# A change to a kernel

A Trainium2 kernel in raw Bass. Each change is traced through the code before it is run; then its result is given, and at the end why.

## The inputs

From the reference program:

~~~python
D_MODEL = 1024
BATCH = 1
SEQ = 512
DEPTH = 1
GRID_W = 64
CTX_LEN = 256
D_HYENA = 512
HYENA_ORDER = 2
FILTER_EMB = 33
FILTER_WIDTH = 64
FILTER_TARGET = 1e-2
FAST_DECAY_PCT = 0.3
SLOW_DECAY_PCT = 1.5
N_HEADS = 4
HEAD_DIM = 64
D_ATTN = N_HEADS * 2 * HEAD_DIM
ROPE_BASE = 10000.0
Q_BLOCK = 128
D_FF = ((8 * D_MODEL + 3 * 256 - 1) // (3 * 256)) * 256
EPS = 1e-6
OFF_Q = (HYENA_ORDER + 1) * D_HYENA
OFF_K = OFF_Q + D_ATTN
OFF_V = OFF_K + D_ATTN
OFF_G = OFF_V + D_ATTN
N_COLS = OFF_G + 2 * D_MODEL
DEPTH_2 = 2
N_MIXERS = 2
CHUNK = 128
GMLP_WIDTH = 2 * D_MODEL
GMLP_GROUPS = 8
GMLP_GROUP_DIM = GMLP_WIDTH // GMLP_GROUPS
FOX_HEAD_DIM = 64
FOX_HEADS = D_MODEL // FOX_HEAD_DIM
FOX_WIDTH = FOX_HEADS * FOX_HEAD_DIM
D_FF_2 = 4 * D_MODEL
N_GMLP = (DEPTH_2 + 1) // 2
N_FOX = DEPTH_2 // 2
RMS_EPS = 1e-6
LN_EPS = 1e-5
_drawn_inputs = setup_inputs
def setup_inputs(seed=0):
    out = dict(first_inputs(seed))
    for name, value in second_inputs(seed + 1).items():
        if name != "x":
            out[name + "_2"] = value
    return out
def setup_inputs(seed=0):
    import zlib
    import numpy as np
    out = dict(_drawn_inputs(seed))
    spreads = {}
    factors = {'g_mix_post': 2.955,
     'g_ffn_post': 3.081,
     'hy_conv_b': 8.0,
     'hy_f_b1': 3.416,
     'hy_f_b2': 2.826,
     'hy_f_freq': 8.0,
     'lambda_q1': 8.0,
     'lambda_k1': 8.0,
     'lambda_q2': 3.493,
     'att_subln_g': 4.174,
     'gmlp_ln_g_2': 7.426,
     'gmlp_ln_b_2': 7.322,
     'fox_q_g_2': 8.0,
     'fox_k_g_2': 8.0,
     'mix_norm_g_2': 3.221}
    for name, (base, spread) in spreads.items():
        noise = np.random.default_rng([zlib.crc32(name.encode()), seed]).standard_normal(out[name].shape)
        drawn = base * np.exp(spread * noise) if base else spread * noise
        out[name] = __import__('jax').numpy.asarray(drawn.astype(out[name].dtype))
    for name, factor in factors.items():
        out[name] = (out[name] * factor).astype(out[name].dtype)
    return out
~~~

## The kernel

This version passes the check below. Parts that the changes do not touch are left out, as marked.

~~~python
import math
from contextlib import ExitStack
import concourse.bass as bass
from concourse import mybir
F32 = mybir.dt.float32
F32R = mybir.dt.float32r
ALU = mybir.AluOpType
ACT = mybir.ActivationFunctionType
AX = mybir.AxisListType
P = 128
D = 1024
KD = D // P
L = 512
NT = L // P
# ... lines 15 to 19 left out
HC = HY // P
FF = 2816
FC = FF // P
# ... lines 23 to 34 left out
TB, CB = {}, {}
_t, _c = 0, RING
for _n, _nt, _nc in PHASES:
    TB[_n], CB[_n] = _t, _c
# ... lines 39 to 49 left out
NORMS = ["mix_pre", "ctx", "mix_post", "ffn_pre", "ffn_post", "g_mix", "mlp0", "fox", "mlp1"]
def build(nc, a):
    ctx = ExitStack()
    with ctx:
        def sb(name, shape, dt=F32):
            return ctx.enter_context(nc.sbuf_tensor(name, shape, dt))
        def sem(name):
            return ctx.enter_context(nc.semaphore(name))
        def overlay(start, specs):
            with ExitStack() as s:
                if start:
                    s.enter_context(nc.sbuf_tensor(f"gap_{specs[0][0]}", [P, start // 4], F32))
                return [s.enter_context(nc.sbuf_tensor(n, sh, dt)) for n, sh, dt in specs]
        KB = 1024
# ... lines 64 to 70 left out
        ones_d = sb("ones_d", [P, P])
# ... lines 72 to 81 left out
        sq = [work[:, i, :] for i in range(2)]
        tmp = [work[:, 2 + i, :] for i in range(2)]
        std = sb("std", [P, L])
        ssq = sb("ssq", [P, L])
        rstd = sb("rstd", [P, L])
        cvec = work[:].rearrange("p (w a) n -> p w (a n)", w=2)
        HB = 0
        BIG = 32 * KB
        hh, hl = overlay(HB, [("h_hi", [P, KD, L], F32R), ("h_lo", [P, KD, L], F32R)])
        fE, fO = overlay(HB, [("filt_e", [P, NT, 2 * HY], F32), ("filt_o", [P, NT, 2 * HY], F32)])
        (ff_out,) = overlay(HB, [("ff_out", [P, KD, L], F32)])
        (ghi,) = overlay(HB, [("gate_hi", [P, 16, L], F32R)])
        Gr0, Gs0, Gr1, Gs1 = overlay(BIG, [(n, [P, NT, HY], F32) for n in ("gr0", "gs0", "gr1", "gs1")])
        Gr, Gs = [Gr0, Gr1], [Gs0, Gs1]
        C0, S0, dec, fw3, zT, fw1, fw2, hd, targ, tn, fab = overlay(BIG + 32 * KB, [
# ... lines 97 to 99 left out
        hb, prod = overlay(BIG + 83 * KB, [("hbias", [1, 2, HY], F32), ("ada_prod", [P, D], F32)])
        (xsq,) = overlay(BIG, [("x_sq_pool", [P, L], F32)])
        Cm, Sm, n0, n1, x2T, uT, pad0, pad1 = overlay(BIG + 32 * KB, [
# ... lines 103 to 106 left out
        (pw,) = overlay(BIG + 72 * KB, [("pointwise", [P, 2, 4, L], F32)])
        zhi, zlo, ohi, olo = overlay(BIG, [("z_hi", [P, HC, L], F32R), ("z_lo", [P, HC, L], F32R),
                                           ("o_hi", [P, HC, L], F32R), ("o_lo", [P, HC, L], F32R)])
        hch, hcl, qT, kT, vN, cxT, cosT, sinT, qe, r1, r2 = overlay(BIG + 16 * KB, [
# ... lines 111 to 113 left out
            ("r1", [P, L], F32), ("r2", [P, L], F32)])
        pp, aT = overlay(BIG + 64 * KB, [("pp", [P, 2, 2, NKEY], F32), ("aT", [P, KT, L], F32)])
        mxh, mxl, sgm, mt = overlay(BIG + 32 * KB, [("mixed_hi", [P, KD, L], F32R), ("mixed_lo", [P, KD, L], F32R),
                                              ("sgm", [P, 2, 2, L], F32), ("mt", [P, 2, 2, L], F32)])
        (mo,) = overlay(BIG, [("mix_out", [P, KD, L], F32)])
        hidh, hidl, sil = overlay(BIG, [("hid_hi", [P, FC, L], F32R), ("hid_lo", [P, FC, L], F32R),
                                        ("silu", [P, 2, L], F32)])
        vT, guT, wsT, bsb, vn, gt, mean, lrs = overlay(BIG, [
            ("g_v", [P, 16, L], F32), ("g_u", [P, 16, L], F32), ("wsT", [P, 8, P], F32), ("bsb", [P, 8, P], F32),
# ... lines 123 to 133 stand in the diff
        acc, aux = bank[0:4], bank[4:8]
        with ExitStack() as s:
            sc0, sc1, trT = (s.enter_context(nc.psum_tensor(n, [P, 2 * L], F32)) for n in ("scores0", "scores1", "weightsT"))
        scores = [sc0, sc1]
        w_landed = [sem(f"w_landed{i}") for i in range(RING)]
        w_hi, w_lo, w_used, ada_used, c_free = (sem(n) for n in ("w_hi", "w_lo", "w_used", "ada_used", "c_free"))
        d_cols, d_filt, d_dft, d_att, d_x, d_ws, d_wf, d_c, d_out, d_filt2 = (sem(n) for n in (
            "d_cols", "d_filt", "d_dft", "d_att", "d_x", "d_ws", "d_wf", "d_c", "d_out", "d_filt2"))
        d_cvec = sem("d_cvec")
        consts, c_silu, ada_ready, lam_prod, lam_mm, lam_exp, lam_ready = (sem(n) for n in (
            "consts", "c_silu", "ada_ready", "lam_prod", "lam_mm", "lam_exp", "lam_ready"))
        f_mm, f_arg, f_sin, f_ab, f_eo, g_mm, g_used, f_dve, f_dec = (sem(n) for n in (
            "f_mm", "f_arg", "f_sin", "f_ab", "f_eo", "g_mm", "g_used", "f_dve", "f_dec"))
        nm_sq, nm_sum, nm_std, nm_rstd, nm_tmp, h_hi, h_lo, x_new = (sem(n) for n in (
            "nm_sq", "nm_sum", "nm_std", "nm_rstd", "nm_tmp", "h_hi_s", "h_lo_s", "x_new"))
        nm_ssq, nm_dsq, nm_used, x_squared = (sem(n) for n in ("nm_ssq", "nm_dsq", "nm_used", "x_squared"))
        hy_pad, hy_conv, hy_tr, hy_nat = (sem(n) for n in ("hy_pad", "hy_conv", "hy_tr", "hy_nat"))
        hy_u, hy_pw, hy_y, hy_inv, hy_yd, hy_z, hy_zhi, hy_zlo = (sem(n) for n in (
            "hy_u", "hy_pw", "hy_y", "hy_inv", "hy_yd", "hy_z", "hy_zhi", "hy_zlo"))
        v_step = sem("v_step")
        x_sg, x_g1, x_gl, x_ln, log_done = (sem(n) for n in ("x_sg", "x_g1", "x_gl", "x_ln", "log_done"))
        d_crow = [sem(f"d_crow{i}") for i in range(2)]
        kv_ev, q_rot, q_done, v_tr, v_nat = (sem(n) for n in (
            "kv_ev", "q_rot", "q_done", "v_tr", "v_nat"))
        a_s, a_mx, a_p, a_cm, a_tr, a_ev, a_o, a_sq, a_ss, a_std, a_tmp, a_hi, a_lo, a_ch = (sem(n) for n in (
            "a_s", "a_mx", "a_p", "a_cm", "a_tr", "a_ev", "a_o", "a_sq", "a_ss", "a_std", "a_tmp", "a_hi", "a_lo", "a_ch"))
        m_sg, m_t, m_sum, m_hi, m_lo = (sem(n) for n in ("m_sg", "m_t", "m_sum", "m_hi", "m_lo"))
        o_ev = sem("o_ev")
        s_silu, s_prod, s_hi, s_lo, f_ev = (sem(n) for n in ("s_silu", "s_prod", "s_hi", "s_lo", "f_ev"))
# ... lines 163 to 172 stand in the diff
        def col(name, k=0, n=1, rows=P):
            return cols[0:rows, COLS[name] + k:COLS[name] + k + n]
        ACOL = {"mix_pre": 0, "ctx": 8, "mix_post": 16, "ffn_pre": 24, "ffn_post": 32}
        def adac(part, k, which=0):
            m = (part * KD + k) * 2 + which
            return ada[:, m:m + 1]
        def norm_of(name):
            if name == "ctx":
                return cxT, (lambda k: acol[:, 8 + k:9 + k]), (lambda k: adac(0, k, 1)), hch, hcl, CTX
            if name == "mix_pre":
                return xT, (lambda k: acol[:, k:k + 1]), (lambda k: adac(0, k)), hh, hl, L
            if name == "ffn_pre":
                return xT, (lambda k: acol[:, 24 + k:25 + k]), (lambda k: adac(3, k)), hh, hl, L
# ... lines 186 to 189 left out
            g, o = {"g_mix": ("mixn", 0), "mlp0": ("mlpn", 0), "fox": ("mixn", 8), "mlp1": ("mlpn", 8)}[name]
            return xT, (lambda k: col(g, o + k)), (lambda k: zcol[:, 0:1]), hh, hl, L
        def fox_steps(engine, step):
            step(0, None, None, 0)
            step(1, 0, None, 1)
            with engine.Fori(0, 3) as j:
# ... lines 196 to 205 left out
        PRE = [n for n in NORMS if n not in ("mix_post", "ffn_post")]
        block = ctx.enter_context(nc.Block())
        @block.sync
        def _(sp):
# ... lines 210 to 221 left out
            with sp.Fori(1, ADA_T // RING) as i:
                for s in range(RING):
                    sp.wait_ge(ada_used, i * RING + (s - RING + 1))
                    sp.dma_start(raw[s][:], a["w"][bass.ds(i * RING + s, 1)].rearrange("o p k n -> p (o k) n")).then_inc(w_landed[s], 16)
# ... lines 226 to 228 left out
            with sp.Fori(1, TILES // RING) as i:
                for s in range(RING):
                    sp.wait_ge(w_lo, i * RING + (s - RING + 1))
                    sp.dma_start(raw[s][:], a["w"][bass.ds(i * RING + (s + ADA_T), 1)].rearrange("o p k n -> p (o k) n")).then_inc(w_landed[s], 16)
        @block.gpsimd
        def _(g):
# ... lines 235 to 246 left out
            for k in range(KD):
                if k == 0:
                    g.tensor_tensor(ssq[:], xT[:, 0, :], xT[:, 0, :], ALU.mult).then_inc(nm_ssq, 1)
# ... lines 250 to 253 left out
                g.tensor_tensor(ssq[:], ssq[:], xsq[:], ALU.add).then_inc(nm_ssq, 1)
            with g.Fori(0, TB["g_in"] // RING) as i:
                for s in range(RING):
                    g.wait_ge(w_hi, i * RING + (s + 1))
                    g.tensor_tensor(wlo[s][:], raw[s][:], whi[s][:].bitcast(F32), ALU.subtract).then_inc(w_lo, 1)
# ... lines 259 to 261 left out
            with g.Fori(TB["g_in"] // RING, TILES // RING) as i:
                for s in range(RING):
                    g.wait_ge(w_hi, i * RING + (s + 1))
                    g.tensor_tensor(wlo[s][:], raw[s][:], whi[s][:].bitcast(F32), ALU.subtract).then_inc(w_lo, 1)
        @block.scalar
        def _(act):
# ... lines 268 to 272 left out
            def one(ap):
                return ap.rearrange("p (o n) -> p o n", o=1)
# ... lines 275 to 285 left out
            def roots_table():
                act.preload_act_table_set("natural_log_exp_and_others")
            def norm_act(name):
# ... lines 289 to 299 left out
                bank_ = acc[3] if name == "mix_pre" else aux[3]
# ... lines 301 to 339 left out
            for c in range(8):
                act.wait_ge(hy_tr, c + 1)
                dst = n0 if c < 4 else n1
                A(dst[:, :, (c % 4) * P:(c % 4 + 1) * P], aux[c % 2][:].rearrange("p (t n) -> p t n", t=NT), ACT.Copy).then_inc(hy_nat, 1)
            for c in range(HC):
                act.wait_ge(hy_z, c + 1)
                A(zhi[:, c, :], tmp[c % 2][:], ACT.Copy).then_inc(hy_zhi, 1)
# ... lines 347 to 350 left out
            def v_natural(h):
                act.wait_ge(v_tr, h + 1)
                A(vN[:, h, 0:4, :], aux[2][:].rearrange("p (t n) -> p t n", t=4), ACT.Copy)
                A(vN[:, h, 4:6, :], aux[3][:, 0:CTX].rearrange("p (t n) -> p t n", t=2), ACT.Copy).then_inc(v_nat, 1)
            for u in range(12):
# ... lines 356 to 362 left out
                A(qe[:, u % 2, 0:L], acc[t % 4][:], ACT.Copy).then_inc(c_free, 1)
# ... lines 364 to 367 left out
                if u >= 4:
                    A(kT[:, u - 4, L:NKEY] if u < 8 else qe[:, u % 2, L:NKEY], aux[u % 2][:, 0:CTX], ACT.Copy).then_inc(kv_ev, 1)
# ... lines 370 to 372 left out
            for n in range(ATT_STEPS + 4):
# ... lines 374 to 381 left out
                if 2 <= n < ATT_STEPS + 2:
# ... lines 383 to 387 left out
                    A(aT[:, 4:6, qi * P:(qi + 1) * P], trT[:, L:NKEY].rearrange("p (t n) -> p t n", t=2), ACT.Copy).then_inc(a_ev, 1)
                if n > NT:
                    h = (n - 2) // NT - 1
                    if n % NT == 2:
                        act.wait_ge(a_o, h + 1)
                        A(sq[0][:], aux[2][:], ACT.Square).then_inc(a_sq, 1)
# ... lines 394 to 396 left out
                    if n % NT == 0 and h >= 0:
                        act.wait_ge(a_tmp, h + 1)
                        A(ohi[:, h, :], tmp[0][:], ACT.Copy).then_inc(a_hi, 1)
            act.wait_ge(a_tmp, HEADS)
            A(ohi[:, HEADS - 1, :], tmp[0][:], ACT.Copy).then_inc(a_hi, 1)
            act.preload_act_table(ACT.Sigmoid)
            with act.Fori(0, 2) as i:
                for jj in range(4):
# ... lines 405 to 410 left out
                    A(sgm[:, jj % 2, 1, :], acc[1][:], ACT.Sigmoid).then_inc(m_sg, 1)
                    hi_split(t + 4, (3 * jj + 4) % RING)
                    act.wait_ge(m_sum, i * 4 + (jj + 1))
                    A(mxh[:, bass.ds(i * 4 + jj, 1), :], one(mt[:, jj % 2, 0, :]), ACT.Copy).then_inc(m_hi, 1)
# ... lines 415 to 421 left out
            act.preload_act_table(ACT.Silu)
            with act.Fori(0, FC // 2) as i:
                for s in range(RING):
                    v = i * RING + (TB["gateup"] + s)
# ... lines 426 to 430 left out
                    else:
                        act.wait_ge(c_free, i * RING + (CB["gateup"] + s + 1))
                        A(hidh[:, bass.ds(i * 2 + p, 1), :], one(tmp[p][:]), ACT.Copy).then_inc(s_hi, 1)
            roots_table()
            for v in range(TB["down"], TB["down"] + 24):
                hi_split(v + 2, (v + 2) % RING)
            norm_act("ffn_post")
            act.dma_start(wsT[:], a["ws"]).then_inc(d_ws, 16)
            act.dma_start(bsb[:], a["bs"]).then_inc(d_ws, 16)
            norm_act("g_mix")
            norm_apply_act("g_mix")
            act.preload_act_table(ACT.Gelu_apprx_tanh)
            with act.Fori(0, 4) as i:
                for s in range(RING):
                    v = i * RING + (TB["g_in"] + s)
# ... lines 446 to 470 stand in the diff
                    act.wait_ge(gsp, c - 1)
                A(vn[:, c % 2, :], aux[c % 2][:], ACT.Copy).then_inc(gvn, 1)
                if c >= 1:
                    act.wait_ge(gtm, c)
                    A(ghi[:, c - 1, :], gt[:, (c - 1) % 2, 1, :], ACT.Copy).then_inc(ghis, 1)
            act.wait_ge(gtm, 16)
            A(ghi[:, 15, :], gt[:, 1, 1, :], ACT.Copy).then_inc(ghis, 1)
            for v in range(TB["g_out"], TB["g_out"] + 16):
                hi_split(v + 2, (v + 2) % RING)
            def mlp_up(i, base, nbase):
                for s in range(RING):
# ... lines 482 to 484 left out
                    A(sq[s % 2][:], acc[s][:], ACT.Relu).then_inc(c_free, 1)
                    act.wait_ge(m_rsq, i * RING + (nbase + s + 1))
                    A(mh[:, bass.ds(i * 4 + s, 1), :], tmp[s % 2][:].rearrange("p (o n) -> p o n", o=1), ACT.Copy).then_inc(m_rhi, 1)
            def mlp(layer, last):
                for half in range(2):
                    n = layer * 2 + half
                    with act.Fori(0, 4) as i:
                        mlp_up(i, TB[f"up{layer}{'ab'[half]}"], n * 16)
                    b = TB[f"dn{layer}{'ab'[half]}"]
# ... lines 494 to 505 stand in the diff
            A(lf[:, 1, :], lf[:, 0, :], ACT.Abs).then_inc(x_lf, 1)
            act.wait_ge(x_lf, 2)
            A(lf[:, 2, :], lf[:, 1, :], ACT.Exp, scale=-1.0).then_inc(x_lf, 1)
            act.wait_ge(x_lf, 3)
            A(lf[:, 1, :], lf[:, 2, :], ACT.Ln, bias=ones[0:16, 0:1]).then_inc(x_lf, 1)
            act.wait_ge(x_c, 2)
            act.dma_start(a["scratch"][0], cpos[:]).then_inc(d_c, 16)
            act.dma_start(a["scratch"][1], cneg[:]).then_inc(d_c, 16)
            act.wait_ge(d_c, 32)
            act.wait_ge(x_ini, 2)
            def fox_act(g, a_, b_, par):
                if g is not None:
                    v0 = g * RING + TB["fox"]
                    for e in range(2):
                        act.dma_start(qa[65:66, par, e, :], a["scratch"][0, one_of(g * 2 + e), :]).then_inc(d_crow[par], 16)
                        act.dma_start(ka[64:65, par, e, :], a["scratch"][1, one_of(g * 2 + e), :]).then_inc(d_crow[par], 16)
                def weights_out(pair, n):
                    e, qi = n // 4, n % 4
                    act.wait_ge(x_pt, pair * 8 + (n + 1))
                    A(fpT[:, e, 0:qi + 1, qi * P:(qi + 1) * P], aux[2][:, 0:(qi + 1) * P].rearrange("p (t n) -> p t n", n=P), ACT.Copy).then_inc(x_pe, 1)
                for n in range(8):
                    if g is not None:
                        if n in (2, 4):
                            s = n // 2 - 1
                            act.wait_ge(w_used, v0 + (s + 1))
                            A(fsq[:, s, :], acc[s][:], ACT.Square).then_inc(x_sq, 1)
                        if n == 6:
                            act.wait_ge(w_used, v0 + 3)
                            A(fvT[:], acc[2][:], ACT.Copy).then_inc(x_vt, 1)
                        if n == 7:
                            act.wait_ge(x_vtr, g + 1)
                            A(fvn[:, par, :, :], aux[3][:].rearrange("p (t n) -> p t n", t=NT), ACT.Copy).then_inc(x_vn, 1)
                        if n % 2 == 0:
                            hi_split(v0 + (n // 2 + 2), (n // 2 + 2) % RING)
                    if a_ is not None:
# ... lines 541 to 547 left out
                        if n == 1:
                            act.wait_ge(x_g1, a_ + 1)
                            A(fsg[:, 1 - par, :], fsg[:, 1 - par, :], ACT.Ln).then_inc(x_gl, 1)
                        if n == 2:
                            act.wait_ge(x_gl, a_ + 1)
                            A(fsg[:, 1 - par, :], fsg[:, 1 - par, :], ACT.Exp, scale=-1.0).then_inc(x_sg, 1)
                    if b_ is not None:
                        if n == 0:
                            weights_out(b_, 7)
                        if n == 3:
                            act.wait_ge(x_og, b_ * 2 + 2)
                            A(foh[:, one_of(b_), :], one(fog[:]), ACT.Copy).then_inc(x_hi, 1)
                    if g is not None and n in (4, 5):
# ... lines 561 to 563 left out
                        A(r, (aux[3], acc[3])[s][:], ACT.Ln, bias=epsc[:, 0:1]).then_inc(x_ln, 1)
                        act.wait_ge(x_ln, g * 2 + (s + 1))
                        A(r, r, ACT.Exp, scale=-0.5).then_inc(x_std, 1)
                if g is not None:
                    act.wait_ge(w_used, v0 + 4)
                    A(fsg[:, par, :], acc[3][:], ACT.Exp, scale=-1.0).then_inc(x_gt, 1)
            def one_of(index):
                return bass.ds(index, 1)
            fox_steps(act, fox_act)
            for v in range(TB["fox_out"], TB["fox_out"] + 8):
                hi_split(v + 2, (v + 2) % RING)
            norm_act("mlp1")
            norm_apply_act("mlp1")
            mlp(1, True)
            for k in range(KD):
                act.wait_ge(c_free, CB["dn1b"] + k + 1)
                act.dma_start(a["out"][:, k, :], xT[:, k, :]).then_inc(d_out, 16)
            act.wait_ge(d_out, 16 * KD)
# ... lines 582 to 593 stand in the diff
                if last:
                    m1.then_inc(w_used, 1)
            def chunks(t, n0, n1):
                return [t[:, k, :] for k in range(n0, n1)]
            def norm_pe(name):
                W = norm_of(name)[5]
                if name in AFTER_POST:
                    m = AFTER_POST.index(name)
                    for k in range(KD):
                        pe.wait_ge(nm_sq, m * KD + k + 1)
                        mm(aux[3][:], ones_d[:], sq[k % 2][:], start=k == 0, stop=k == KD - 1).then_inc(nm_used, 1)
                else:
                    pe.wait_ge(nm_ssq, (SUMMED.index(name) + 1) * KD)
                    bank_ = acc[3] if name == "mix_pre" else aux[3]
                    mm(bank_[:, 0:W], ones_d[:], ssq[:, 0:W], start=True, stop=True).then_inc(nm_sum, 1)
            def first_tiles(v, norm):
                n = PRE.index(norm)
                pe.wait_ge(w_lo, v + 2)
                for k in range(KD):
                    pe.wait_ge(h_lo, n * KD + k + 1)
                    for s in range(2):
                        mm(acc[s][:], whi[s][:, k, :], hh[:, k, :], start=k == 0, stop=False)
                        mm(acc[s][:], whi[s][:, k, :], hl[:, k, :], start=False, stop=False)
                        m1 = mm(acc[s][:], wlo[s][:, k, :], hh[:, k, :], start=False, stop=k == KD - 1)
                        if k == KD - 1:
                            m1.then_inc(w_used, 1)
            def first_group(name, norm):
                pe.wait_ge(c_free, CB[name])
                first_tiles(TB[name], norm)
                for s in range(2, 4):
                    tile(TB[name] + s, s, acc[s][:], *H)
            H = (chunks(hh, 0, KD), chunks(hl, 0, KD))
            pe.wait_ge(d_filt, 48)
            mm(aux[0][0:64, :], fw1[:], zT[:], start=True, stop=True).then_inc(f_mm, 1)
            pe.wait_ge(consts, 2)
            pe.wait_ge(lam_prod, 1)
            mm(acc[1][:, 0:2], ones[0:64, :], small[0:64, 4:6], start=True, stop=True).then_inc(lam_mm, 1)
            pe.wait_ge(f_sin, 1)
            mm(aux[1][0:64, :], fw2[:], hd[0:64, :], start=True, stop=True).then_inc(f_mm, 1)
# ... lines 633 to 667 left out
            pe.wait_ge(c_free, CB["qkv"])
# ... lines 669 to 687 left out
            def rotate(u):
                pe.wait_ge(c_free, CB["qkv"] + u + 1)
                if u:
                    pe.wait_ge(q_done, u)
                mm(aux[2][:], rot[:], qe[:, u % 2, 0:L], start=True, stop=True).then_inc(q_rot, 1)
            def v_transposes(h):
                pe.wait_ge(c_free, CB["qkv"] + h + 9)
# ... lines 695 to 703 left out
            for u in range(12):
# ... lines 705 to 707 left out
                if u == 4:
                    pe.wait_ge(h_lo, 2 * KD)
# ... lines 710 to 726 left out
            pe.wait_ge(c_free, CB["mix"])
# ... lines 728 to 730 left out
            for n in range(ATT_STEPS + 4):
                if n < ATT_STEPS:
                    h, qi = n // NT, n % NT
                    for m in range(2):
# ... lines 735 to 737 left out
                        mm(scores[m][:, 0:L], qT[r, h, qi * P:(qi + 1) * P], kT[r, h, 0:L], start=True, stop=True)
                        mm(scores[m][:, L:NKEY], qT[r, h, qi * P:(qi + 1) * P], kT[r, h, L:NKEY], start=True, stop=True).then_inc(a_s, 1)
# ... lines 740 to 747 left out
                if n > NT and n % NT in (1, 2):
# ... lines 749 to 751 left out
                    half = n % NT - 1
                    for t in range(3 * half, 3 * half + 3):
                        m1 = mm(aux[2][:], vN[:, h, t, :], aT[:, t, :], start=t == 0, stop=t == KT - 1)
                    if half:
                        m1.then_inc(a_o, 1)
                if n > NT and n % NT == 3:
                    pe.wait_ge(a_sq, h + 1)
                    mm(aux[3][:], ones_hd[:], sq[0][:], start=True, stop=True).then_inc(a_ss, 1)
            pe.wait_ge(a_p, 2 * ATT_STEPS)
            with pe.Fori(0, 2) as i:
# ... lines 762 to 812 stand in the diff
            def spatial(c):
                pe.wait_ge(gvn, c + 1)
                if c >= 4:
                    pe.wait_ge(gta, c - 3)
                for t in range(NT):
                    m1 = mm(acc[c % 4][:, t * P:(t + 1) * P], vn[:, c % 2, t * P:(t + 1) * P], wsT[:, c // 2, :], start=True, stop=True)
                m1.then_inc(gsp, 1)
            for c in range(16):
                pe.wait_ge(gv, c + 1)
                if c >= 2:
                    pe.wait_ge(gvn, c - 1)
                for t in range(NT):
                    m1 = nc.tensor.transpose(aux[c % 2][:, t * P:(t + 1) * P], vT[:, c, t * P:(t + 1) * P], ident[:])
                m1.then_inc(gtr, 1)
                if c:
# ... lines 828 to 863 stand in the diff
            def fox_pe(g, a_, b_, par):
                ap_ = 1 - par
                def half(n):
                    s, part = n // 2, n % 2
                    if part == 0 and a_ is not None:
                        freed, count = ((x_qk, g * 2 - 1), (x_qk, g * 2), (x_vt, g), (x_gt, g))[s]
                        pe.wait_ge(freed, count)
                    if n == 6:
                        pe.wait_ge(x_std, g * 2 + 2)
                    tile(g * RING + (TB["fox"] + s), s, acc[s][:], chunks(hh, 4 * part, 4 * part + 4), chunks(hl, 4 * part, 4 * part + 4),
                         blocks=4, first_block=4 * part, start=part == 0, stop=part == 1, last=part == 1)
                def score(n):
# ... lines 876 to 879 left out
                    if n >= 2 or b_ is not None:
                        pe.wait_ge(x_p, a_ * 8 + (n - 1))
                    mm(aux[qi % 2][:, 0:(qi + 1) * P], qa[:, ap_, e, qi * P:(qi + 1) * P], ka[:, ap_, e, 0:(qi + 1) * P],
                       start=True, stop=True).then_inc(x_s, 1)
                def weights_t(pair, n):
                    e, qi = n // 4, n % 4
                    pe.wait_ge(x_pn, pair * 8 + (n + 1))
                    if n or b_ is not None:
                        pe.wait_ge(x_pe, pair * 8 + n)
                    for t in range(qi + 1):
                        m1 = nc.tensor.transpose(aux[2][:, t * P:(t + 1) * P], fp[:, qi % 2, t * P:(t + 1) * P], ident[:])
# ... lines 891 to 897 left out
                for n in range(8):
# ... lines 899 to 910 left out
                    if g is not None and n == 3:
# ... lines 912 to 916 left out
                        mm(aux[3][:], blk64[:], fsq[:, 0, :], start=True, stop=True).then_inc(x_ss, 1)
                    if g is not None and n == 4:
# ... lines 919 to 921 left out
                        mm(acc[3][:], blk64[:], fsq[:, 1, :], start=True, stop=True).then_inc(x_ss, 1)
# ... lines 923 to 936 left out
            pe.wait_ge(c_free, CB["fox_out"])
# ... lines 938 to 944 left out
        def _(v):
            V = nc.vector
            TT = V.tensor_tensor
            STT = V.scalar_tensor_tensor
            step = [0]
            def then(ins):
                step[0] += 1
                ins.then_inc(v_step, 1)
                v.wait_ge(v_step, step[0])
            def one(ap):
                return ap.rearrange("p (o n) -> p o n", o=1)
# ... lines 956 to 966 left out
            def norm_dve(name):
                v.wait_ge(nm_std, NORMS.index(name) + 1)
# ... lines 969 to 1062 left out
            for o in range(2):
                for f in range(4):
# ... lines 1065 to 1074 left out
                    TT(gs, t[2], t[3], ALU.add).then_inc(hy_y, 1)
# ... lines 1076 to 1088 left out
            for u in range(8):
                v.wait_ge(c_free, CB["qkv"] + u + 1)
# ... lines 1091 to 1095 left out
                TT(qT[:, u, :] if u < 4 else kT[:, u - 4, 0:L], r1[:], r2[:], ALU.add).then_inc(q_done, 1)
# ... lines 1097 to 1100 left out
            for n in range(ATT_STEPS + 4):
                if n < ATT_STEPS:
                    for m in range(2):
# ... lines 1104 to 1106 left out
                        V.tensor_scalar(small[:, b:b + 1], small[:, b + 2:b + 3], -0.125, None, ALU.mult).then_inc(a_mx, 1)
                if 1 <= n <= ATT_STEPS:
# ... lines 1109 to 1115 left out
                    STT(out=p0, in0=p1, scalar=small[:, b1 + 2:b1 + 3], in1=p0, op0=ALU.mult, op1=ALU.add).then_inc(a_cm, 1)
                if n > NT:
                    h = (n - 3) // NT - 1
                    if n % NT == 3:
# ... lines 1120 to 1122 left out
                        STT(out=tmp[0][:], in0=aux[2][:], scalar=small[:, 6:7], in1=rstd[:], op0=ALU.mult, op1=ALU.mult).then_inc(a_tmp, 1)
                    if n % NT == 0 and h >= 0:
                        v.wait_ge(a_hi, h + 1)
                        TT(olo[:, h, :], tmp[0][:], ohi[:, h, :].bitcast(F32), ALU.subtract).then_inc(a_lo, 1)
            v.wait_ge(a_hi, HEADS)
            TT(olo[:, HEADS - 1, :], tmp[0][:], ohi[:, HEADS - 1, :].bitcast(F32), ALU.subtract).then_inc(a_lo, 1)
            with v.Fori(0, 2) as i:
                for jj in range(4):
                    b = jj % 2
                    v.wait_ge(m_sg, i * 4 + (jj + 1))
                    v.wait_ge(w_used, i * 12 + (TB["mix"] + 3 * jj + 3))
                    TT(mt[:, b, 0, :], sgm[:, b, 0, :], acc[2][:], ALU.mult)
                    TT(mt[:, b, 1, :], sgm[:, b, 1, :], acc[3][:], ALU.mult).then_inc(c_free, 4)
                    v.wait_ge(c_free, i * 16 + (CB["mix"] + 4 * jj + 4))
                    TT(mt[:, b, 0, :], mt[:, b, 0, :], mt[:, b, 1, :], ALU.add).then_inc(m_sum, 1)
                    v.wait_ge(m_hi, i * 4 + (jj + 1))
                    TT(mxl[:, bass.ds(i * 4 + jj, 1), :], one(mt[:, b, 0, :]), mxh[:, bass.ds(i * 4 + jj, 1), :].bitcast(F32),
                       ALU.subtract).then_inc(m_lo, 1)
            def evacuate(name, dst, n_tiles, add=False, norm=None):
# ... lines 1142 to 1144 left out
                with v.Fori(0, 2) as i:
                    for s in range(4):
                        v.wait_ge(w_used, i * (4 * n_tiles) + (TB[name] + n_tiles * (s + 1)))
                        d = dst[:, bass.ds(i * 4 + s, 1), :]
                        if add:
                            TT(d, one(acc[s][:]), d, ALU.add).then_inc(c_free, 1)
                        else:
                            V.tensor_copy(d, one(acc[s][:])).then_inc(c_free, 1)
                        if norm:
                            v.wait_ge(c_free, i * 4 + (CB[name] + s + 1))
                            TT(one(sq[0][:]), d, d, ALU.mult).then_inc(nm_dsq, 1)
                            v.wait_ge(nm_dsq, i * 4 + (e * KD + s + 1))
                            TT(ssq[:], ssq[:], sq[0][:], ALU.add).then_inc(nm_ssq, 1)
                v.wait_ge(c_free, CB[name] + 8)
            evacuate("wout", mo, 1, norm="mix_post")
# ... lines 1160 to 1163 left out
            with v.Fori(0, FC // 2) as i:
                for p in range(2):
                    v.wait_ge(s_silu, i * 2 + (p + 1))
                    v.wait_ge(w_used, i * 4 + (TB["gateup"] + 2 * p + 2))
                    TT(tmp[p][:], sil[:, p, :], acc[2 * p + 1][:], ALU.mult).then_inc(c_free, 2)
                    v.wait_ge(s_hi, i * 2 + (p + 1))
                    TT(hidl[:, bass.ds(i * 2 + p, 1), :], one(tmp[p][:]), hidh[:, bass.ds(i * 2 + p, 1), :].bitcast(F32),
                       ALU.subtract).then_inc(s_lo, 1)
            evacuate("down", ff_out, 3, norm="ffn_post")
            norm_dve("ffn_post")
# ... lines 1174 to 1185 stand in the diff
                TT(glo[:, c, :], gt[:, c % 2, 1, :], ghi[:, c, :].bitcast(F32), ALU.subtract).then_inc(glos, 1)
            for c in range(16):
                if c >= 2:
                    g_lo(c - 2)
                v.wait_ge(gsp, c + 1)
                TT(gt[:, c % 2, 0, :].rearrange("p (t n) -> p t n", n=P), acc[c % 4][:].rearrange("p (t n) -> p t n", n=P),
                   bsb[:, c // 2:c // 2 + 1, :].to_broadcast([P, NT, P]), ALU.add).then_inc(gta, 1)
                v.wait_ge(gta, c + 1)
                TT(gt[:, c % 2, 1, :], gt[:, c % 2, 0, :], guT[:, c, :], ALU.mult).then_inc(gtm, 1)
# ... lines 1195 to 1200 stand in the diff
                for half in range(2):
                    n = 16 * (layer * 2 + half)
                    with v.Fori(0, 4) as i:
                        for s in range(4):
                            v.wait_ge(c_free, i * 4 + (CB[f"up{layer}{'ab'[half]}"] + s + 1))
                            TT(tmp[s % 2][:], sq[s % 2][:], sq[s % 2][:], ALU.mult).then_inc(m_rsq, 1)
                            v.wait_ge(m_rhi, i * 4 + (n + s + 1))
                            TT(ml[:, bass.ds(i * 4 + s, 1), :], one(tmp[s % 2][:]), mh[:, bass.ds(i * 4 + s, 1), :].bitcast(F32),
                               ALU.subtract).then_inc(m_rlo, 1)
                    evacuate(f"dn{layer}{'ab'[half]}", xT, 2, add=True, norm="fox" if layer == 0 and half == 1 else None)
            mlp(0)
            V.memset(qa[64:66, :, :], 1.0).then_inc(x_ini, 1)
            V.memset(ka[64:66, :, :], 1.0).then_inc(x_ini, 1)
            norm_dve("fox")
            norm_apply("fox")
            v.wait_ge(x_lf, 4)
            then(V.memset(lf[:, 2, :], 1.0))
            then(STT(out=lf[:, 3, :], in0=lf[:, 0, :], scalar=0.0, in1=lf[:, 1, :], op0=ALU.min, op1=ALU.subtract))
            V.tensor_tensor_scan(cpos[:], lf[:, 2, :], lf[:, 3, :], 0.0, ALU.mult, ALU.add).then_inc(x_c, 1)
            v.wait_ge(x_c, 1)
            V.tensor_scalar(cneg[:], cpos[:], -1.0, None, ALU.mult).then_inc(x_c, 1)
            v.wait_ge(x_c, 2)
            def fox_dve(g, a_, b_, par):
                ap_ = 1 - par
                def head_out(pair, buf, e):
                    v.wait_ge(x_o, pair * 2 + (e + 1))
                    r = slice(64 * e, 64 * e + 64)
                    TT(fog[r, :], aux[3][r, :], fsg[r, buf, :], ALU.mult).then_inc(x_og, 1)
# ... lines 1229 to 1237 left out
                for n in range(8):
                    if a_ is not None:
# ... lines 1240 to 1243 left out
                        TT(b[:, qi * P:W], b[:, qi * P:W], cmask[:], ALU.add).then_inc(x_mk, 1)
                        v.wait_ge(x_mk, a_ * 8 + (n + 1))
                        V.reduce_max(small[:, 56 + n:57 + n], b[:, 0:W], AX.X).then_inc(x_rc, 1)
                        v.wait_ge(x_rc, a_ * 8 + (n + 1))
                        V.tensor_scalar(small[:, 40 + n:41 + n], small[:, 56 + n:57 + n], -1.0, None, ALU.mult).then_inc(x_mx, 1)
                        if n == 0:
                            v.wait_ge(x_gt, a_ + 1)
                            V.tensor_scalar(fsg[:, ap_, :], fsg[:, ap_, :], 1e18, 1.0, ALU.min, ALU.add).then_inc(x_g1, 1)
# ... lines 1252 to 1254 left out
                    if b_ is not None:
                        if n == 2:
                            head_out(b_, par, 1)
                        if n == 4:
                            v.wait_ge(x_hi, b_ + 1)
                            TT(fol[:, bass.ds(b_, 1), :], one(fog[:]), foh[:, bass.ds(b_, 1), :].bitcast(F32), ALU.subtract).then_inc(x_lo, 1)
                    if g is not None and n in (5, 6):
                        normalize(n - 5)
                    if a_ is not None:
                        v.wait_ge(x_p, a_ * 8 + (n + 1))
                        V.reciprocal(small[:, 64 + n:65 + n], small[:, 48 + n:49 + n]).then_inc(x_rd, 1)
                        v.wait_ge(x_rd, a_ * 8 + (n + 1))
                        V.tensor_scalar(fp[:, qi % 2, 0:W], fp[:, qi % 2, 0:W], small[:, 64 + n:65 + n], None, ALU.mult).then_inc(x_pn, 1)
            fox_steps(v, fox_dve)
            v.wait_ge(x_lo, 8)
            V.memset(tmp[1][:, 0:1], 0.0).then_inc(c_free, 32)
# ... lines 1271 to 1306 left out
def _layout(np, x):
    w_in = _blocks(np, x["w_in"][0])
    gate, up = _blocks(np, x["w_ffn_gate"][0]), _blocks(np, x["w_ffn_up"][0])
    hy_up, att_up = _blocks(np, x["w_hy_up"][0]), _blocks(np, x["w_att_up"][0])
    down = _blocks(np, x["w_ffn_down"][0])
    g_in, g_out = _blocks(np, x["gmlp_w_in_2"][0]), _blocks(np, x["gmlp_w_out_2"][0])
    fox = _blocks(np, x["fox_w_in_2"][0][:, :4096])
# ... lines 1314 to 1334 left out
    def wide(name, m):
        b = ADA_T + TB[name]
        w[b:b + 16:2] = m[:, :, :8]
        w[b + 1:b + 16:2] = m[:, :, 8:]
    wide("g_out", g_out)
    for layer in range(2):
        w1, w2 = _blocks(np, x["mlp_w1_2"][layer]), _blocks(np, x["mlp_w2_2"][layer])
        for half in range(2):
# ... lines 1343 to 1400 left out
~~~

## The check

Each version is built for the chip and then run in the instruction-level simulator with its race detector on. The run must end, and the outputs must be finite and agree with the reference within bounds. A version can fail by a data race, a semaphore race, a deadlock, NaN or inf, wrong values, a read of memory that it has not written, or a refusal by the build. The simulator fills memory that was never written with NaN and refuses most reads of bytes that still belong to an earlier tile.

## Change 1, to the kernel above

~~~diff
--- before.py
+++ after.py
@@ -123,11 +123,12 @@
             ("vn", [P, 2, L], F32), ("gt", [P, 2, 2, L], F32), ("lmean", [P, L], F32), ("lrs", [P, L], F32)])
         (glo,) = overlay(BIG, [("gate_lo", [P, 16, L], F32R)])
         mh, ml, = overlay(BIG, [("mlp_hi", [P, 16, L], F32R), ("mlp_lo", [P, 16, L], F32R)])
-        foh, fol, wf, fsq, qa, ka, fvT, fvn, fsg, fp, fog, fpT = overlay(BIG, [
-            ("fo_hi", [P, KD, L], F32R), ("fo_lo", [P, KD, L], F32R), ("wf", [P, KD, 16], F32),
+        foh, fol, fsq, qa, ka, fvT, fvn, fsg, fp, fog, fpT = overlay(BIG, [
+            ("fo_hi", [P, KD, L], F32R), ("fo_lo", [P, KD, L], F32R),
             ("fsq", [P, 2, L], F32),
             ("qa", [66, 2, 2, L], F32), ("ka", [66, 2, 2, L], F32), ("fvT", [P, L], F32), ("fvn", [P, 2, NT, P], F32),
             ("fsg", [P, 2, L], F32), ("fp", [P, 2, L], F32), ("fog", [P, L], F32), ("fpT", [P, 2, NT, L], F32)])
+        wf, wfh, wfl = overlay(BIG + 88 * KB, [("wf", [P, KD, 16], F32), ("wf_hi", [P, KD, 16], F32R), ("wf_lo", [P, KD, 16], F32R)])
         lf, cpos, cneg = overlay(BIG + 76 * KB, [("lf", [16, 4, L], F32), ("cpos", [16, L], F32), ("cneg", [16, L], F32)])
         with ExitStack() as s:
             bank = [s.enter_context(nc.psum_tensor(f"bank{i}", [P, L], F32)) for i in range(8)]
@@ -163,10 +164,10 @@
         gl, gmean, gxc, gsq, gss, gstd, grs, gvt, gv, gtr, gvn, gsp, gta, gtm, ghis, glos, gws = (sem(n) for n in (
             "g_gelu", "g_mean_mm", "g_xc", "g_sq", "g_ss", "g_std", "g_rs", "g_vt", "g_vdone", "g_tr", "g_vn",
             "g_sp", "g_ta", "g_tm", "g_his", "g_los", "g_ws"))
-        gmd = sem("g_mean_done")
+        gmd, gsm = sem("g_mean_done"), sem("g_sum")
         m_r, m_rsq, m_rhi, m_rlo, m_dn = (sem(n) for n in ("m_relu", "m_rsq", "m_rhi", "m_rlo", "m_dn"))
         x_fl, x_lf, x_c, x_ini = (sem(n) for n in ("x_fl", "x_lf", "x_c", "x_ini"))
-        x_lfv = sem("x_lfv")
+        x_wfh, x_wfl = sem("x_wfh"), sem("x_wfl")
         x_sq, x_ss, x_std, x_qk, x_vt, x_vtr, x_vn, x_gt, x_s, x_mk, x_mx, x_p, x_rc, x_rd, x_pn, x_pt, x_pe, x_o, x_og, x_hi, x_lo = (
             sem(n) for n in ("x_sq", "x_ss", "x_std", "x_qk", "x_vt", "x_vtr", "x_vn", "x_gt", "x_s", "x_mk",
                              "x_mx", "x_p", "x_rc", "x_rd", "x_pn", "x_pt", "x_pe", "x_o", "x_og", "x_hi", "x_lo"))
@@ -446,25 +447,23 @@
                     hi_split(v + 2, (s + 2) % RING)
                     act.wait_ge(w_used, v + 1)
                     A(vT[:, bass.ds(i * 4 + s, 1), :], acc[s][:].rearrange("p (o n) -> p o n", o=1), ACT.Gelu_apprx_tanh).then_inc(c_free, 1)
-            act.wait_ge(gmean, 1)
-            A(mean[:], aux[0][:], ACT.Copy, scale=0.5).then_inc(gmd, 1)
-            with act.Fori(0, 4) as i:
+            def g_u(i):
                 for s in range(RING):
                     v = i * RING + (TB["g_in"] + 16 + s)
                     hi_split(v + 2, (s + 2) % RING)
                     act.wait_ge(w_used, v + 1)
                     A(guT[:, bass.ds(i * 4 + s, 1), :], acc[s][:].rearrange("p (o n) -> p o n", o=1), ACT.Gelu_apprx_tanh).then_inc(c_free, 1)
+            g_u(0)
+            act.wait_ge(gmean, 1)
+            A(mean[:], aux[0][:], ACT.Copy, scale=0.5).then_inc(gmd, 1)
+            with act.Fori(1, 3) as i:
+                g_u(i)
             roots_table()
-            for c in range(16):
-                act.wait_ge(gxc, c + 1)
-                if c >= 2:
-                    act.wait_ge(gss, c - 1)
-                A(sq[c % 2][:], vT[:, c, :], ACT.Square).then_inc(gsq, 1)
-            act.wait_ge(gss, 16)
+            act.wait_ge(gss, 1)
             inverse_root(lrs[:], aux[1][:], gstd, eps=1, scale=0.5)
-            for c in range(16):
-                act.wait_ge(gvt, c + 1)
-                A(vT[:, c, :], vT[:, c, :], ACT.Identity, bias=col("ln_b", c)).then_inc(gv, 1)
+            act.preload_act_table(ACT.Gelu_apprx_tanh)
+            g_u(3)
+            roots_table()
             for c in range(16):
                 act.wait_ge(gtr, c + 1)
                 if c >= 2:
@@ -494,12 +493,14 @@
                     for v in range(b, b + 16):
                         if v + 2 < TILES:
                             hi_split(v + 2, (v + 2) % RING)
+            act.dma_start(wf[:], a["wf"]).then_inc(d_wf, 16)
+            act.wait_ge(d_wf, 16)
+            A(wfh[:], wf[:], ACT.Copy).then_inc(x_wfh, 1)
             norm_act("mlp0")
             norm_apply_act("mlp0")
             mlp(0, False)
             norm_act("fox")
             norm_apply_act("fox")
-            act.dma_start(wf[:], a["wf"]).then_inc(d_wf, 16)
             act.wait_ge(x_fl, 1)
             A(lf[:, 0, :], aux[0][0:16, :], ACT.Identity, bias=col("b_f", rows=16)).then_inc(x_lf, 1)
             act.wait_ge(x_lf, 1)
@@ -582,12 +583,14 @@
         @block.tensor
         def _(pe):
             mm = nc.tensor.matmul
-            def tile(v, s, bank_, xh, xl, blocks=8, start=True, stop=True, last=True, first_block=0, free=None):
+            def tile(v, s, bank_, xh, xl, blocks=8, start=True, stop=True, last=True, first_block=0, free=None, last_in=None):
                 pe.wait_ge(w_lo, v + 1)
                 if free is not None:
                     pe.wait_ge(c_free, free)
                 for k in range(blocks):
                     b = first_block + k
+                    if last_in is not None and k == blocks - 1:
+                        pe.wait_ge(*last_in)
                     m1 = mm(bank_, whi[s][:, b, :], xh[k], start=start and k == 0, stop=False)
                     mm(bank_, whi[s][:, b, :], xl[k], start=False, stop=False)
                     m1 = mm(bank_, wlo[s][:, b, :], xh[k], start=False, stop=stop and k == blocks - 1)
@@ -762,51 +765,50 @@
                 for jj in range(4):
                     v = i * 12 + (TB["mix"] + 3 * jj)
                     c = i * 16 + (CB["mix"] + 4 * jj)
-                    tile(v, (3 * jj) % 4, acc[0][:], *H, free=c - 3)
+                    tile(v, (3 * jj) % 4, acc[0][:], *H)
                     tile(v + 1, (3 * jj + 1) % 4, acc[1][:], *H)
                     s = (3 * jj + 2) % 4
                     if jj == 0:
                         pe.wait_ge(a_lo, HEADS)
-                    tile(v + 2, s, acc[2][:], chunks(zhi, 0, 4), chunks(zlo, 0, 4), blocks=4, last=False)
+                    tile(v + 2, s, acc[2][:], chunks(zhi, 0, 4), chunks(zlo, 0, 4), blocks=4, last=False, free=c)
                     tile(v + 2, s, acc[3][:], chunks(ohi, 0, 4), chunks(olo, 0, 4), blocks=4, first_block=4)
-            pe.wait_ge(c_free, CB["wout"])
-            pe.wait_ge(m_lo, KD)
+                    pe.wait_ge(m_sg, i * 4 + (jj + 1))
+            pe.wait_ge(m_lo, KD - 1)
             with pe.Fori(0, 2) as i:
                 for s in range(4):
-                    tile(i * 4 + (TB["wout"] + s), s, acc[s][:], chunks(mxh, 0, KD), chunks(mxl, 0, KD), free=i * 4 + (CB["wout"] + s - 3))
+                    tile(i * 4 + (TB["wout"] + s), s, acc[s][:], chunks(mxh, 0, KD), chunks(mxl, 0, KD),
+                         free=i * 4 + (CB["wout"] + s - 3), last_in=(m_lo, KD) if s == 0 else None)
             norm_pe("mix_post")
             norm_pe("ffn_pre")
             first_group("gateup", "ffn_pre")
             with pe.Fori(1, FC // 2) as i:
                 for s in range(4):
                     tile(i * 4 + (TB["gateup"] + s), s, acc[s][:], *H, free=i * 4 + (CB["gateup"] + s - 3))
-            pe.wait_ge(c_free, CB["down"])
-            pe.wait_ge(s_lo, FC)
+            pe.wait_ge(s_lo, FC - 1)
             with pe.Fori(0, 2) as i:
                 for cc in range(4):
                     for part in range(3):
                         n0_, n1_ = 8 * part, min(8 * part + 8, FC)
                         s = (3 * cc + part) % 4
                         tile(i * 12 + (TB["down"] + 3 * cc + part), s, acc[cc][:], chunks(hidh, n0_, n1_), chunks(hidl, n0_, n1_),
-                             blocks=n1_ - n0_, start=part == 0, stop=part == 2,
+                             blocks=n1_ - n0_, start=part == 0, stop=part == 2, last_in=(s_lo, FC) if cc == 0 and part == 2 else None,
                              free=i * 4 + (CB["down"] + cc - 3) if part == 0 else None)
             norm_pe("ffn_post")
             norm_pe("g_mix")
-            def g_in(first):
-                if first == 0:
-                    first_group("g_in", "g_mix")
-                with pe.Fori(1 if first == 0 else 0, 4) as i:
-                    for s in range(4):
-                        tile(i * 4 + (TB["g_in"] + first + s), s, acc[s][:], *H, free=i * 4 + (CB["g_in"] + first + s - 3))
-            g_in(0)
-            pe.wait_ge(c_free, CB["g_in"] + 16)
-            for c in range(16):
-                m1 = mm(aux[0][:], ones_d[:], vT[:, c, :], start=c == 0, stop=c == 15)
-            m1.then_inc(gmean, 1)
-            g_in(16)
-            for c in range(16):
-                pe.wait_ge(gsq, c + 1)
-                mm(aux[1][:], ones_d[:], sq[c % 2][:], start=c == 0, stop=c == 15).then_inc(gss, 1)
+            def g_in(i):
+                for s in range(4):
+                    tile(i * 4 + (TB["g_in"] + s), s, acc[s][:], *H, free=i * 4 + (CB["g_in"] + s - 3))
+            first_group("g_in", "g_mix")
+            with pe.Fori(1, 4) as i:
+                g_in(i)
+            g_in(4)
+            pe.wait_ge(gsm, 16)
+            mm(aux[0][:], ones_d[:], ssq[:], start=True, stop=True).then_inc(gmean, 1)
+            with pe.Fori(5, 7) as i:
+                g_in(i)
+            pe.wait_ge(gsq, 1)
+            mm(aux[1][:], ones_d[:], ssq[:], start=True, stop=True).then_inc(gss, 1)
+            g_in(7)
             pe.wait_ge(c_free, CB["g_out"])
             pe.wait_ge(gws, 1)
             pe.wait_ge(gstd, 1)
@@ -828,36 +830,37 @@
                     spatial(c - 1)
             spatial(15)
             pe.wait_ge(gta, 16)
-            pe.wait_ge(glos, 16)
-            def wide(name, xh, xl):
+            pe.wait_ge(glos, 15)
+            def wide(name, xh, xl, lo_done, count):
                 with pe.Fori(0, 2) as i:
                     for cc in range(4):
                         for part in range(2):
                             tile(i * 8 + (TB[name] + 2 * cc + part), (2 * cc + part) % 4, acc[cc][:], chunks(xh, 8 * part, 8 * part + 8),
                                  chunks(xl, 8 * part, 8 * part + 8), start=part == 0, stop=part == 1,
-                                 free=i * 4 + (CB[name] + cc - 3) if part == 0 else None)
-            wide("g_out", ghi, glo)
+                                 free=i * 4 + (CB[name] + cc - 3) if part == 0 else None,
+                                 last_in=(lo_done, count) if cc == 0 and part == 1 else None)
+            wide("g_out", ghi, glo, glos, 16)
             def mlp(layer):
                 for half in range(2):
                     up, dn = f"up{layer}{'ab'[half]}", f"dn{layer}{'ab'[half]}"
                     if half == 0:
                         first_group(up, f"mlp{layer}")
-                    else:
-                        pe.wait_ge(c_free, CB[up])
                     with pe.Fori(1 if half == 0 else 0, 4) as i:
                         for s in range(4):
-                            tile(i * 4 + (TB[up] + s), s, acc[s][:], *H, free=i * 4 + (CB[up] + s - 3))
-                    pe.wait_ge(c_free, CB[dn])
-                    pe.wait_ge(m_rlo, 16 * (layer * 2 + half + 1))
-                    wide(dn, mh, ml)
+                            tile(i * 4 + (TB[up] + s), s, acc[s][:], *H, free=i * 4 + (CB[up] + s - 3),
+                                 last_in=(c_free, CB[up]) if s == 0 else None)
+                    n = 16 * (layer * 2 + half + 1)
+                    pe.wait_ge(m_rlo, n - 1)
+                    wide(dn, mh, ml, m_rlo, n)
             norm_pe("mlp0")
             mlp(0)
             norm_pe("fox")
-            pe.wait_ge(h_lo, 6 * KD)
-            pe.wait_ge(d_wf, 16)
-            for part in (hh, hl):
-                for k in range(KD):
-                    m1 = mm(aux[0][0:16, :], wf[:, k, :], part[:, k, :].bitcast(F32), start=part is hh and k == 0, stop=part is hl and k == KD - 1)
+            pe.wait_ge(x_wfl, 1)
+            for k in range(KD):
+                pe.wait_ge(h_lo, PRE.index("fox") * KD + k + 1)
+                mm(aux[0][0:16, :], wfh[:, k, :], hh[:, k, :], start=k == 0, stop=False)
+                mm(aux[0][0:16, :], wfh[:, k, :], hl[:, k, :], start=False, stop=False)
+                m1 = mm(aux[0][0:16, :], wfl[:, k, :], hh[:, k, :], start=False, stop=k == KD - 1)
             m1.then_inc(x_fl, 1)
             pe.wait_ge(c_free, CB["fox"])
             pe.wait_ge(x_lf, 1)
@@ -1174,12 +1177,25 @@
             residual("ffn_post")
             norm_dve("g_mix")
             norm_apply("g_mix")
+            then(V.memset(ssq[:], 0.0))
+            with v.Fori(0, 4) as i:
+                for s in range(4):
+                    v.wait_ge(c_free, i * 4 + (CB["g_in"] + s + 1))
+                    TT(one(ssq[:]), one(ssq[:]), vT[:, bass.ds(i * 4 + s, 1), :], ALU.add).then_inc(gsm, 1)
+                    v.wait_ge(gsm, i * 4 + (s + 1))
             v.wait_ge(gmd, 1)
             for c in range(16):
-                TT(vT[:, c, :], vT[:, c, :], mean[:], ALU.subtract).then_inc(gxc, 1)
+                then(TT(vT[:, c, :], vT[:, c, :], mean[:], ALU.subtract))
+                if c == 0:
+                    then(TT(ssq[:], vT[:, 0, :], vT[:, 0, :], ALU.mult))
+                    continue
+                then(TT(sq[0][:], vT[:, c, :], vT[:, c, :], ALU.mult))
+                m1 = TT(ssq[:], ssq[:], sq[0][:], ALU.add)
+            m1.then_inc(gsq, 1)
             v.wait_ge(gstd, 1)
             for c in range(16):
-                STT(out=vT[:, c, :], in0=vT[:, c, :], scalar=col("ln_g", c), in1=lrs[:], op0=ALU.mult, op1=ALU.mult).then_inc(gvt, 1)
+                then(STT(out=vT[:, c, :], in0=vT[:, c, :], scalar=col("ln_g", c), in1=lrs[:], op0=ALU.mult, op1=ALU.mult))
+                V.tensor_scalar(vT[:, c, :], vT[:, c, :], col("ln_b", c), None, ALU.add).then_inc(gv, 1)
             v.wait_ge(gws, 1)
             def g_lo(c):
                 v.wait_ge(ghis, c + 1)
@@ -1195,6 +1211,8 @@
             g_lo(14)
             g_lo(15)
             evacuate("g_out", xT, 2, add=True, norm="mlp0")
+            v.wait_ge(x_wfh, 1)
+            TT(wfl[:], wf[:], wfh[:].bitcast(F32), ALU.subtract).then_inc(x_wfl, 1)
             norm_dve("mlp0")
             norm_apply("mlp0")
             def mlp(layer):
~~~

### Trace

1. Hunks in order.
   - The fox overlay drops `wf`, so later tiles move down 512 B. `wf`, `wfh`, `wfl` go to BIG+88 KB.
   - Semaphores `gsm`, `x_wfh`, `x_wfl` come in and `x_lfv` goes.
   - ACT's g_in phase becomes `g_u(i)`, with mean and root placed between groups. The squares and bias pass leave ACT.
   - The `wf` DMA moves ahead of `norm_act("mlp0")`.
   - PE's `tile` gains `last_in`.
   - mix, wout, down, g_out, up and dn get looser waits, and g_in is regrouped.
   - The `wf` product becomes three F32R products.
   - DVE sums `ssq`, squares, applies `ln_b` and makes `wfl`.

2. Space. The fox tiles add up to 16+16+4+8+8+2+4+4+4+2+16 = 84 KB, so `fpT` is 68..84 KB. `lf`, `cpos`, `cneg` are 76..88 KB. The new trio is 88..89.5 KB. Does a live tile cover it when the DMA lands? The g_v list adds up to 32+32+4+4+4+8+2+2 = 88 KB and ends exactly there. `mh`/`ml` end at 64 KB. `silu` held 88..92 KB, so the region already reached that far; its last DVE read precedes the down phase, whose result ACT has since waited for. No live tile is hit.

3. `wf` writers. The DMA fills all of `wf`, ACT waits `d_wf` 16, then copies to `wfh` and increments `x_wfh`. DVE waits for that and writes `wfl`; PE waits `x_wfl` 1. ACT gets there after the g_out splits, and DVE waits only after the g_out evacuation. Thus no cycle. PRE places fox at index 5, so the last `h_lo` wait is 5*8+8 = 48, the old 6*KD. Stationary and moving operands are both F32R and the product drops only low times low, as in `tile`.

4. Mix. Banks acc[0] and acc[1] lost the wait `free=c - 3` on the acc[0] tile. Can PE overwrite one that ACT is reading? PE ends each jj with `pe.wait_ge(m_sg, i * 4 + (jj + 1))`, and `m_sg` rises on the Sigmoid of acc[1]. The Trainium skill states that ScalarE's queue is strict FIFO; DVE already relies on that one increment for both sigmoids. At jj=0 the earlier `c_free` CB["mix"] and `a_p` waits cover the banks. acc[2] and acc[3] now wait for `free=c`; the preceding jj's +4 reaches exactly c. ACT reaches m_sg of jj using tiles v and v+1 only, so no deadlock shows. ACT lines 405 to 410 are left out, but the acc[1] line is printed.

5. Wout. The s=0 wait is CB["wout"]-3, and increments of 4 turn CB-4 into CB, so all four banks are free. `m_lo` 7 covers chunks 0..6; k=7 waits for 8. Closed.

6. Down. The last gateup trip increments `c_free` by 2 twice: CB-4, CB-2, CB. cc=0 asks CB-3 and gets CB-2: acc[0] and acc[1] are free. cc=1 asks CB-2, which suffices for acc[1]. cc=2 asks CB-1 and gets CB. `s_lo` 21 covers chunks 0..20. Chunk 21 is read at part 2, k=5 (blocks=6), behind `s_lo` 22. DVE increments in both phases.

7. g_in on PE. Tiles 0..3, 4..15, 16..19; then mean; 20..27; variance; 28..31. ACT matches: four v trips, `g_u(0)`, mean, trips 1 and 2, root, `g_u(3)`. Does tile 28 have its weights while ACT sits at `gss`? `hi_split(v + 2)` in trip 2, s=2 and 3, made tiles 28 and 29. PE issues the variance matmul before tile 28 anyway. It needs `gsq`, which needs `gmd`, which needs `gmean`, which needs `gsm` 16 and 16 increments of `c_free` from the v trips. The chain has no loop.

8. `ssq` accesses. The memset is followed by a v_step wait; its last PE reader (norm) led to the ffn_post rstd that DVE used. Each add waits for `c_free` CB+c+1, then its own `gsm`. PE reads it at gsm 16. DVE overwrites it only after `gmd`, which follows `gmean`. The variance matmul comes at `gsq`. The g_out accumulation follows `gstd`, hence `gss`. Closed.

9. DVE sum of squares. The unwaited add reads `sq[0]` and writes `ssq`; is it finished before the next c? At c=1 the add is issued, then c=2's subtract runs with a v_step wait, then the `sq[0]` write, again waited, then the next add. The Trainium skill warns that back-to-back reads after writes on VectorE can be stale and that an intervening operation or a semaphore removes this; it also calls the queue strict FIFO. A later completed instruction stands between each pair. c=15 ends with `gsq`, after which DVE waits `gstd`.

10. Values. The mean is `ones_d` (D=1024 scaling) times 0.5 over 2048 entries, and the variance keeps `scale=0.5`. STT applies gain and lrs behind `then`, and `tensor_scalar` adds `ln_b`, then increments `gv`. Sixteen `gv` increments still match PE. No printed line still waits on `gvt` or `gxc`.

11. g_out. `gta` 16 stays, so the spatial banks are read out. `glos` 15 covers chunks 0..14; chunk 15 is part 1, k=7 of cc=0, behind 16. `g_lo(15)` precedes the evacuation.

12. Up, second half. The s=0 wait CB[up]-3 equals CB[dn]+5: the second acc[0] evacuation. Could ACT and DVE both increment `c_free` at once? The tile's `w_used` comes after its last matmul, behind `c_free` CB[up], so ACT's first increment follows all eight of DVE's. Later trips meet the same constant already satisfied.

13. Dn. `m_rlo` n-1 implies fifteen ACT increments, and cc=0 needs only CB[dn]-3. DVE's first evacuation needs `w_used` of two tiles, the second behind `m_rlo` n; DVE had waited for CB[dn] before that product. Chunk 15 of `mh`/`ml` is read only at k=7. Banks 1..3 ask CB-2, -1 and 0. Closed.

14. Semaphores printed total about 150, under the 256 on the core, of which some are reserved. The riskiest new spots are the shared `c_free` count at the second up half, closed by `last_in=(c_free, CB[up])`, and acc[0] in mix, closed by the `m_sg` wait. No fault was found; the forecast is a pass, with residual risk in the left-out lines.

Verdict before the run: it passes the check (chance of passing: 88 in 100).

### Result

The version passed the check.

## Why change 1 passed

A near version failed with a semaphore race:

~~~text
SemaphoreRace: Activation (I-1695) increments semaphore 108:c_free from 184 to 185 and is not ordered after DVE (I-10845)'s wait for it >= 184, which can be met by DVE (I-10808) (incremented it to 182), DVE (I-10820) (incremented it to 183), DVE (I-10832) (incremented it to 184) and also by DVE (I-10808) (incremented it to 182), DVE (I-10820) (incremented it to 183) and this update: on hardware the wait may pass after either.
~~~

From that version to this one:

~~~diff
--- before.py
+++ after.py
@@ -848,5 +848,6 @@
                     with pe.Fori(1 if half == 0 else 0, 4) as i:
                         for s in range(4):
-                            tile(i * 4 + (TB[up] + s), s, acc[s][:], *H, free=i * 4 + (CB[up] + s - 3))
+                            tile(i * 4 + (TB[up] + s), s, acc[s][:], *H, free=i * 4 + (CB[up] + s - 3),
+                                 last_in=(c_free, CB[up]) if s == 0 else None)
                     n = 16 * (layer * 2 + half + 1)
                     pe.wait_ge(m_rlo, n - 1)
~~~

The easiest place to break is the second half of each MLP. Hunk 7 removes PE's `pe.wait_ge(c_free, CB[up])` there, so the first up tile starts on `free=i * 4 + (CB[up] + s - 3)`, which at s=0 is `CB[up]` - 3. `acc[0]` is free then, but DVE still owes three increments for `acc[1]`, `acc[2]` and `acc[3]`. Afterwards it waits at `v.wait_ge(c_free, CB[name] + 8)`, the same value as `CB[up]`.

Without the `last_in` argument, PE could finish that tile while those three were outstanding. ACT's Relu, `A(sq[s % 2][:], acc[s][:], ACT.Relu).then_inc(c_free, 1)`, could then supply a count that DVE's wait accepts in place of the last of those three. The near version's message says this: DVE's wait for 184 can be met by DVE's 182, 183 and 184, or by 182, 183 and ACT's update. The ids are likely this wait and this Relu at up0b, since `CB` values are not printed.

`last_in=(c_free, CB[up]) if s == 0 else None` holds PE before the last block, ahead of the tile's `w_used` increment that ACT needs. ACT's first increment therefore follows all eight of DVE's. The deciding rule is the message's: a wait must not be satisfiable by different sets of increments.

On a chip. No chip run of this version is shown, and a pass in the simulator leaves that open.

The trace in hindsight. The forecast was right. Step 12 decided it: it asked whether ACT and DVE could both increment `c_free`, and closed this with the `last_in` wait, the very line the near version lacks. Recounted: `CB[up]` - 3 equals `CB[dn]` + 5, the second `acc[0]` evacuation. Step 13 holds too: fifteen ACT increments give `CB[dn]` - 1, above the `CB[dn]` - 3 asked. Steps 3, 4 and 8 lean on lines left out (the waits inside `hi_split`; ACT's first sigmoid in mix; the norm's use of `ssq`). The pass settles, for the simulator only, the doubts over the mix banks, the `ssq` chain and the tiles at 88 KB.

To carry over. When a full wait on a counter shared by two engines is relaxed to free one bank early, check that the next engine to increment it cannot do so until the previous engine's last increment has landed, so that the previous engine's own final wait on that counter can be met only by its own increments.
